# A change to a kernel

A Trainium2 kernel in Tile for eight cores. Each change is traced through the code before it is run; then its result is given, and at the end why.

## The inputs

From the reference program:

~~~python
D_MODEL = 1024
BATCH = 1
SEQ = 256
DEPTH = 2
GRID_W = 64
CTX_LEN = 256
RMS_EPS = 1e-6
N_MOD = 9
D_FF = 2816
POOL_WINDOWS = (2, 4, 8, 16)
POOL_GROUPS = len(POOL_WINDOWS)
POOL_DIM = D_MODEL // 2
POOL_GROUP_DIM = POOL_DIM // POOL_GROUPS
MLA_HEADS = D_MODEL // 128
QK_NOPE_DIM = 64
QK_ROPE_DIM = 32
QK_HEAD_DIM = QK_NOPE_DIM + QK_ROPE_DIM
V_HEAD_DIM = 64
Q_LORA_RANK = 768
KV_LORA_RANK = 256
ROPE_AXIS_DIM = QK_ROPE_DIM // 2
ROPE_THETA = 10000.0
ATTN_SCALE = 1.0 / math.sqrt(QK_HEAD_DIM)
QBLOCK = 128
AB_IN_DIM = POOL_DIM + Q_LORA_RANK + KV_LORA_RANK + QK_ROPE_DIM
AB_OUT_DIM = POOL_DIM + MLA_HEADS * V_HEAD_DIM
CONV_DIM = D_MODEL
CONV_WIDTH = 3
N_EVEN = (DEPTH + 1) // 2
N_ODD = DEPTH // 2
kernel_name = 'hybrid_pool_mla_shortconv_dit_block'
_drawn_inputs = setup_float32
def setup_float32(seed: int = 0) -> dict:
    key = jax.random.key(0)
    ks = jax.random.split(key, 24)
    def nrm(k, shape, scale):
        return jax.random.normal(k, shape, jnp.float32) * scale
    D, F = D_MODEL, D_FF
    return {
        'x': nrm(ks[0], (BATCH, SEQ, D), 1.0),
        'c': nrm(ks[1], (BATCH, D), 1.0),
        'ctx': nrm(ks[2], (BATCH, CTX_LEN, D), 1.0),
        'c_ctx': nrm(ks[3], (D,), 1.0),
        'norm_g': 1.0 + nrm(ks[4], (DEPTH, 3, D), 0.02),
        'w_mod': nrm(ks[5], (DEPTH, D, N_MOD * D), 0.5 * D ** -0.5),
        'b_mod': nrm(ks[6], (DEPTH, N_MOD * D), 0.02),
        'ffn_w_gate': nrm(ks[7], (DEPTH, 2, D, F), D ** -0.5),
        'ffn_w_up': nrm(ks[8], (DEPTH, 2, D, F), D ** -0.5),
        'ffn_w_down': nrm(ks[9], (DEPTH, 2, F, D), F ** -0.5),
        'ab_w_in': nrm(ks[10], (N_EVEN, D, AB_IN_DIM), D ** -0.5),
        'pool_w': nrm(ks[11], (N_EVEN, POOL_GROUPS, POOL_GROUP_DIM, POOL_GROUP_DIM), POOL_GROUP_DIM ** -0.5),
        'pool_scale': 1.0 + nrm(ks[12], (N_EVEN, POOL_DIM), 0.1),
        'q_norm_g': 1.0 + nrm(ks[13], (N_EVEN, Q_LORA_RANK), 0.02),
        'w_uq': nrm(ks[14], (N_EVEN, Q_LORA_RANK, MLA_HEADS * QK_HEAD_DIM), Q_LORA_RANK ** -0.5),
        'kv_norm_g': 1.0 + nrm(ks[15], (N_EVEN, KV_LORA_RANK), 0.02),
        'w_ukv': nrm(ks[16], (N_EVEN, KV_LORA_RANK, MLA_HEADS * (QK_NOPE_DIM + V_HEAD_DIM)), KV_LORA_RANK ** -0.5),
        'ab_w_out': nrm(ks[17], (N_EVEN, AB_OUT_DIM, D), AB_OUT_DIM ** -0.5),
        'conv_w_in': nrm(ks[18], (N_ODD, D, 3 * CONV_DIM), D ** -0.5),
        'conv_w': nrm(ks[19], (N_ODD, CONV_WIDTH, CONV_DIM), CONV_WIDTH ** -0.5),
        'conv_w_out': nrm(ks[20], (N_ODD, CONV_DIM, D), CONV_DIM ** -0.5),
        'final_norm_g': 1.0 + nrm(ks[21], (D,), 0.02),
    }
def setup_float32(seed=0):
    import zlib
    import numpy as np
    out = dict(_drawn_inputs(seed))
    spreads = {}
    factors = {'ctx': 4.654,
     'norm_g': 3.898,
     'q_norm_g': 8.0,
     'w_uq': 2.669,
     'kv_norm_g': 8.0,
     'final_norm_g': 2.765}
    for name, (base, spread) in spreads.items():
        noise = np.random.default_rng([zlib.crc32(name.encode()), seed]).standard_normal(out[name].shape)
        drawn = base * np.exp(spread * noise) if base else spread * noise
        out[name] = __import__('jax').numpy.asarray(drawn.astype(out[name].dtype))
    for name, factor in factors.items():
        out[name] = (out[name] * factor).astype(out[name].dtype)
    return out
def setup_inputs():
    return {k: jnp.asarray(v).astype(jnp.bfloat16) for k, v in setup_float32(0).items()}
~~~

## The kernel

This version passes the check below.

~~~python
import math
import numpy as np
import ml_dtypes
from concourse import mybir
import concourse.bass as bass
BF = mybir.dt.bfloat16
FH = mybir.dt.float16
F32 = mybir.dt.float32
I32 = mybir.dt.int32
AF = mybir.ActivationFunctionType
ALU = mybir.AluOpType
AX = mybir.AxisListType
GROUPS = [list(range(8))]
ALL = ("core_a", "core_b", "hbm")
EPS = 1e-6
SCALE = 1.0 / math.sqrt(96.0)
FB = 2
W1, W2 = 16, 8
T = 16
def input_shard_spec():
    return {
        "x": (None, ALL, None),
        "ctx": (None, ALL, None),
        "c": (None, ALL),
        "c_ctx": (ALL,),
        "w_mod": (None, ALL, None),
        "ffn_w_gate": (None, None, None, ALL),
        "ffn_w_up": (None, None, None, ALL),
        "ffn_w_down": (None, None, ALL, None),
        "pool_w": (None, ("core_a", "core_b"), None, "hbm"),
        "pool_scale": (None, ALL),
        "w_uq": (None, None, ALL),
        "w_ukv": (None, None, ALL),
        "conv_w": (None, None, ALL),
        "conv_w_out": (None, ALL, None),
    }
def _perm():
    return np.array([32 * R + 16 * h + t for h in range(2) for R in range(8) for t in range(T)])
def _rope():
    tok = np.arange(256)
    f = np.power(np.float32(10000.0), -np.arange(0, 16, 2, dtype=np.float32) / np.float32(16))
    ar = (tok // 64)[:, None].astype(np.float32) * f
    ac = (tok % 64)[:, None].astype(np.float32) * f
    cos = np.concatenate([np.cos(ar), np.cos(ar), np.cos(ac), np.cos(ac)], 1)
    sin = np.concatenate([np.sin(ar), np.sin(ar), np.sin(ac), np.sin(ac)], 1)
    return cos.astype(np.float32), sin.astype(np.float32)
def _bands():
    perm = _perm()
    out = np.zeros((4, 256, 256), np.float32)
    t = np.arange(256)
    for g, w in enumerate((2, 4, 8, 16)):
        lo = np.clip(t - w // 2, 0, 255)
        hi = np.clip(t + (w - w // 2 - 1), 0, 255)
        a = np.zeros((256, 256), np.float32)
        for i in range(256):
            a[lo[i]:hi[i] + 1, i] = 1.0 / (hi[i] - lo[i] + 1)
            a[i, i] -= 1.0
        out[g] = a[perm][:, perm]
    return np.repeat(out, 2, axis=0).reshape(8, 2, 128, 256).transpose(0, 2, 1, 3).astype(ml_dtypes.bfloat16)
def kernel(tc, ins, outs):
    E = mybir.EngineType
    with tc.manual_schedule(engines={E.PE, E.DVE, E.Activation, E.Pool, E.SP}):
        _body(tc, ins, outs)
def _body(tc, ins, outs):
    nc = tc.nc
    out = outs[0]
    P = 128
    cos, sin = _rope()
    perm = _perm()
    bf = ml_dtypes.bfloat16
    ident_d = nc.inline_tensor(np.eye(128).astype(bf), name="c_ident")
    two = np.tile(np.eye(32), (2, 2))
    sel_d = nc.inline_tensor(np.concatenate([np.tile(np.eye(T), (8, 1)), np.concatenate([two, 0 * two], 0)], 1).astype(bf), name="c_sel")
    band_d = nc.inline_tensor(_bands(), name="c_band")
    qt = np.concatenate([np.ones((64, 256), np.float32), cos.T[:, perm], sin.T[:, perm]], 0)
    kt = np.concatenate([sin.T[:, perm], cos.T[:, perm], np.zeros((64, 256), np.float32)], 0)
    tabs_d = nc.inline_tensor(np.ascontiguousarray(np.concatenate([qt, kt], 1)), name="c_tabs")
    hi = float(np.float32(EPS).astype(bf))
    eps_np = np.concatenate([np.array([[hi], [EPS - hi]]) * np.ones((2, P)), np.ones((2, P))], 1)
    eps_d = nc.inline_tensor(eps_np.astype(bf), name="c_eps")
    with tc.sbuf_pool(name="sb", bufs=1) as sb, tc.psum_pool(name="ps", bufs=1) as pp:
        V, A, TE, G = nc.vector, nc.scalar, nc.tensor, nc.gpsimd
        def tile(shape, dt, name):
            return sb.tile(list(shape), dt, name=name)
        def rot(shape, dt, name, bufs=2):
            return sb.tile(list(shape), dt, name=name, tag=name, bufs=bufs)
        def ptile(shape, dt, tag):
            return pp.tile(list(shape), dt, name="ps_" + tag, tag=tag, bufs=2 if tag in "gu" else 1)
        def after(dma, ins_):
            tc.add_manual_dep(dma.ins, ins_.ins.name, mybir.DependencyInfo(mybir.DependencyClass.Sync, mybir.DependencyReason.DATA), reason="pace")
        shared = []
        def rtile(shape, dt, name):
            t = tile(shape, dt, name)
            shared.append(t)
            return t
        NMOD = (32, 64, 24, 72)
        r_mod = [rtile([P, 8, n], F32, f"r_mod{i}") for i, n in enumerate(NMOD)]
        NU, NR = 16, 14
        r_u = [rtile([P, 8, 8, T], FH, f"r_u{i}") for i in range(NU)]
        r_p = [[rtile([P, 512], FH, f"r_p{i}_{n}") for n in range(2)] for i in range(NR)]
        r_zq = [rtile([96, 8, P], FH, f"r_zq{h}") for h in range(2)]
        r_ss = [rtile([P, 8, 1], F32, f"r_ss{h}") for h in range(2)]
        r_fin = [rtile([P, 1024], BF, f"r_fin{h}") for h in range(2)]
        nsem = 4 + NU + 2 * NR + 2 + 2 + 2
        junk = tile([P, 256], BF, "junk")
        V.memset(junk[:, 0:1], 0.0)
        warmer = tile([P, 512], BF, "warmer")
        V.memset(warmer[:], 0.0)
        ones = tile([P, P], BF, "ones")
        V.memset(ones[:], 1.0 / 1024.0)
        ones4 = tile([P, P], BF, "ones4")
        V.memset(ones4[:], 1.0 / 256.0)
        cc2 = tile([P, 2], BF, "cc2")
        A.dma_start(out=cc2[:, 0:1], in_=ins["c"][0, :].rearrange("(p o) -> p o", o=1))
        A.dma_start(out=cc2[:, 1:2], in_=ins["c_ctx"][:].rearrange("(p o) -> p o", o=1))
        A.activation(out=junk[:, 1:2], in_=junk[:, 0:1], func=AF.Silu)
        scf = tile([P, 2], F32, "scf")
        A.activation(out=scf[:], in_=cc2[:], func=AF.Silu)
        xs = rot([64, 1024], BF, "t2k", 1)
        nc.sync.dma_start(out=xs[32:64, :], in_=ins["ctx"][0])
        nc.sync.dma_start(out=xs[0:32, :], in_=ins["x"][0])
        wm0 = [rot([P, 3072], BF, "wm", 3) for k in range(3)]
        def load_mod(w, l, k, c0, c1, step=1024):
            for c in range(c0, c1, step):
                nc.sync.dma_start(out=w[:, c:c + step], in_=ins["w_mod"][l, :, k * 3072 + c:k * 3072 + c + step])
        ident = tile([P, P], BF, "ident")
        nc.sync.dma_start(out=ident[:], in_=ident_d[:, :])
        load_mod(wm0[0], 0, 0, 0, 2048)
        epsl = tile([2, 2 * P], BF, "epsl")
        nc.sync.dma_start(out=epsl[:], in_=eps_d[:, :])
        sA = tile([P, P], BF, "sA")
        nc.sync.dma_start(out=sA[0:72, :], in_=ins["b_mod"][0].rearrange("(c p) -> c p", p=P))
        nc.sync.dma_start(out=sA[72:120, :], in_=ins["norm_g"][:].rearrange("l k (c p) -> (l k c) p", p=P))
        nc.sync.dma_start(out=sA[120:128, :], in_=ins["final_norm_g"][:].rearrange("(c p) -> c p", p=P))
        sel = tile([P, 80], BF, "sel")
        def load_ffn(l, i, kk=1, dd=512):
            wg = rot([P, 8, 352], BF, "wg", FB)
            wu = rot([P, 8, 352], BF, "wu", FB)
            wd = rot([P, 3, 1024], BF, "wd", FB)
            def gen():
                for w, src in ((wg, "ffn_w_gate"), (wu, "ffn_w_up")):
                    for q in range(0, 8, kk):
                        yield nc.sync.dma_start(out=w[:, q:q + kk, :],
                                                in_=ins[src][l, i, q * P:(q + kk) * P, :].rearrange("(k p) f -> p k f", p=P))
                for c in range(0, 1024, dd):
                    for j in range(3):
                        m = P if j < 2 else 96
                        yield nc.sync.dma_start(out=wd[0:m, j, c:c + dd], in_=ins["ffn_w_down"][l, i, j * P:j * P + m, c:c + dd])
            return (wg, wu, wd), gen()
        w_a0, g_a0 = load_ffn(0, 0)
        for _ in range(16):
            next(g_a0)
        for _ in g_a0:
            pass
        load_mod(wm0[0], 0, 0, 2048, 3072, 512)
        load_mod(wm0[1], 0, 1, 0, 3072, 512)
        nc.sync.dma_start(out=sel[:], in_=sel_d[:, :])
        sB = tile([96, P], BF, "sB")
        V.memset(sB[:], 0.0)
        for a, b, src in ((0, 72, ins["b_mod"][1].rearrange("(c p) -> c p", p=P)),
                          (80, 82, ins["kv_norm_g"][0].rearrange("(c p) -> c p", p=P)), (82, 85, ins["conv_w"][0])):
            nc.sync.dma_start(out=sB[a:b, :], in_=src)
        nc.sync.dma_start(out=sB[72:80, 0:96], in_=ins["q_norm_g"][0].rearrange("(c p) -> c p", p=96))
        nc.sync.dma_start(out=sB[85:86, 0:64], in_=ins["pool_scale"][:, :])
        win = ins["ab_w_in"][0].rearrange("(k p) f -> p k f", p=P)
        w_kv = tile([P, 8, 288], BF, "w_kv")
        w_q = tile([P, 8, 96], BF, "w_q")
        w_pl = tile([P, 8, P], BF, "w_pl")
        wuq = tile([96, 8, 96], BF, "wuq")
        wukv = tile([P, 2, 128], BF, "wukv")
        tabs = tile([P, 512], F32, "tabs")
        band = tile([P, 2, 256], BF, "band")
        wpool = tile([P, 64], BF, "wpool")
        wo = tile([P, 1024], BF, "wo")
        qtab, ktab = tabs[:, 0:256], tabs[:, 256:512]
        def load_mix():
            pid = nc.sync.partition_id()
            win_q = ins["ab_w_in"][0, :, bass.ds(pid * 96 + 512, 96)].rearrange("(k p) f -> p k f", p=P)
            win_p = ins["ab_w_in"][0, :, bass.ds((pid >> 1) * 128, 128)].rearrange("(k p) f -> p k f", p=P)
            uq = ins["w_uq"][0].rearrange("(k p) f -> p k f", p=96)
            for k in range(0, 8, 2):
                nc.sync.dma_start(out=w_kv[:, k:k + 2, :], in_=win[:, k:k + 2, 1280:1568])
            nc.sync.dma_start(out=wukv[:], in_=ins["w_ukv"][0].rearrange("(k p) f -> p k f", p=P))
            for k in range(0, 8, 2):
                nc.sync.dma_start(out=w_q[:, k:k + 2, :], in_=win_q[:, k:k + 2, :])
            for k in range(0, 8, 4):
                nc.sync.dma_start(out=wuq[:, k:k + 4, :], in_=uq[:, k:k + 4, :])
            for c in range(0, 512, 256):
                nc.sync.dma_start(out=tabs[:, c:c + 256], in_=tabs_d[:, c:c + 256])
            for k in range(0, 8, 2):
                nc.sync.dma_start(out=w_pl[:, k:k + 2, :], in_=win_p[:, k:k + 2, :])
            nc.sync.dma_start(out=wpool[:], in_=ins["pool_w"][0, 0])
            nc.sync.dma_start(out=band[:], in_=band_d[bass.ds(pid, 1), :, :, :].rearrange("o p h f -> (o p) h f"))
            nc.sync.dma_start(out=wo[0:64, :], in_=ins["ab_w_out"][0, bass.ds(pid * 64 + 512, 64), :])
            nc.sync.dma_start(out=wo[64:128, :], in_=ins["ab_w_out"][0, bass.ds(pid * 64, 64), :])
            return pid
        with tc.collective(replica_groups=GROUPS, shared_outs=[t[:] for t in shared], sems=nsem) as cc:
            sems = iter(cc.sems)
            def gather(dst, src, pattern):
                s = next(sems)
                inc = cc.remote_dma_broadcast_einops(dst, src, remote_sem=s, repeat=pattern)
                cc.wait_inc(s, inc, acquire=[dst])
            def scatter(dst, src, pattern, **sizes):
                s = next(sems)
                inc = cc.remote_dma_broadcast_einops(dst, src, remote_sem=s, rearrange=pattern, sizes=sizes)
                cc.wait_inc(s, inc, acquire=[dst])
            iu, ip = iter(r_u), iter(r_p)
            FC = ((0, 128), (1, 128), (2, 96))
            t3 = lambda ap: ap.rearrange("p (r t) -> p r t", t=T)
            def bc8(ap, n=T):
                return ap.unsqueeze(2).to_broadcast([P, 8, n])
            sc = tile([P, 2, 2], FH, "sc")
            V.tensor_copy(out=sc[:, :, 0], in_=scf[:])
            V.tensor_tensor(out=sc[:, :, 1], in0=scf[:], in1=sc[:, :, 0], op=ALU.subtract)
            scv = sc[:].rearrange("p a b -> p (a b)")
            msend = [tile([P, n], F32, f"modsend{i}") for i, n in enumerate(NMOD)]
            def mod_mm(idx, w, at, cols, j0, j1, tag="u"):
                n = (j1 - j0) * cols
                pm = ptile([P, 2 * n], F32, tag)
                for j in range(j0, j1):
                    o = 2 * cols * (j - j0)
                    TE.matmul(pm[:, o:o + 2 * cols], w[:, j * P:(j + 1) * P], scv[:, 0:2 * cols], start=True, stop=True)
                V.tensor_reduce(out=msend[idx][:, at // 2:at // 2 + n], in_=pm[:].rearrange("p (n w) -> p n w", w=2), axis=AX.X, op=ALU.add)
            def mod_send(idx):
                gather(r_mod[idx][:], msend[idx][:], "R p f -> S p R f")
            def mod_sum(idx):
                md = tile([P, NMOD[idx]], F32, f"modsum{idx}")
                V.tensor_reduce(out=md[:], in_=r_mod[idx][:].rearrange("p r f -> p f r"), axis=AX.X, op=ALU.add)
                return md
            bT = {}
            SH, GS, GT = {}, {}, {}
            def ss_coef(key, l, k, m):
                mb = tile([P, 16], F32, "mb" + "%d%d%s" % key)
                V.tensor_tensor(out=mb[:], in0=m, in1=bT[l][:, k * 24:k * 24 + 16], op=ALU.add)
                gs = tile([P, 8], F32, "gs" + "%d%d%s" % key)
                V.scalar_tensor_tensor(out=gs[:], in0=mb[:, 8:16], scalar=1.0, in1=ng(l, k), op0=ALU.add, op1=ALU.mult)
                GS[key], SH[key] = gs[:], mb[:, 0:8]
            def gate_coef(key, l, k, m, mul):
                g2 = tile([P, 8], F32, "gt" + "%d%d%s" % key)
                V.tensor_tensor(out=g2[:], in0=m, in1=bT[l][:, k * 24 + 16:k * 24 + 24], op=ALU.add)
                if mul != 1.0:
                    V.tensor_scalar(out=g2[:], in0=g2[:], scalar1=mul, scalar2=None, op0=ALU.mult)
                GT[key] = g2[:]
            def rsqrt(x, shape):
                n = shape[1]
                y = rot(shape, F32, "rs%d" % n)
                V.tensor_scalar(out=y[:].bitcast(I32), in0=x.bitcast(I32), scalar1=-0.5, scalar2=1594953728.0, op0=ALU.mult, op1=ALU.add)
                r = rot(shape, F32, "rr%d" % n)
                V.tensor_tensor(out=r[:], in0=x, in1=y[:], op=ALU.mult)
                V.tensor_tensor(out=r[:], in0=r[:], in1=y[:], op=ALU.mult)
                q = rot(shape, F32, "rq%d" % n)
                V.scalar_tensor_tensor(out=q[:], in0=r[:], scalar=-2.2533052, in1=r[:], op0=ALU.add, op1=ALU.mult)
                z = rot(shape, F32, "rz%d" % n, 4)
                V.scalar_tensor_tensor(out=z[:], in0=q[:], scalar=2.2825189, in1=y[:], op0=ALU.add, op1=ALU.mult)
                return z
            def stats(h):
                sq = rot([P, 8, T], BF, "sq", 4)
                V.tensor_tensor(out=sq[:], in0=h[:], in1=h[:], op=ALU.mult)
                pms = ptile([P, T], F32, "st")
                TE.matmul(pms[:], epsl[:, 0:P], epsl[:, P:P + T], start=True, stop=False)
                for c in range(8):
                    TE.matmul(pms[:], ones[:], sq[:, c, :], start=False, stop=(c == 7))
                return pms
            def rs_b(rs):
                return rs[:].unsqueeze(1).to_broadcast([P, 8, T])
            def scaled(h, key):
                hg = rot([P, 8, T], F32, "hg")
                V.tensor_tensor(out=hg[:], in0=h[:], in1=bc8(GS[key]), op=ALU.mult)
                return hg
            def norm_tail(hg, pms, key):
                rs = rsqrt(pms[:], (P, T))
                V.tensor_tensor(out=hg[:], in0=hg[:], in1=rs_b(rs), op=ALU.mult)
                us = rot([P, 8, T], FH, "us", 4)
                V.tensor_tensor(out=us[:], in0=hg[:], in1=bc8(SH[key]), op=ALU.add)
                return send_u(us)
            def send_u(us):
                d = next(iu)
                gather(d[:].rearrange("p r c t -> p r (c t)"), us[:].rearrange("p c t -> p (c t)"), "R p f -> S p R f")
                return d
            def update(h, d, gkey):
                y = ptile([P, 8, T], F32, "y")
                for c in range(8):
                    TE.matmul(y[:, c, :], d[c // 4][:, (c % 4) * P:(c % 4 + 1) * P], sel[:, 0:T], start=True, stop=True)
                tmp = rot([P, 8, T], F32, "tmp")
                V.tensor_tensor(out=tmp[:], in0=y[:], in1=bc8(GT[gkey]), op=ALU.mult)
                V.tensor_tensor(out=h[:], in0=h[:], in1=tmp[:], op=ALU.add)
            def down(pairs, n):
                po = ptile([P, 512], F32, "o%d" % n)
                for i, (a, b) in enumerate(pairs):
                    TE.matmul(po[:], a, b[:, n * 512:(n + 1) * 512], start=(i == 0), stop=(i == len(pairs) - 1))
                return po
            def push(po, n, d, eng):
                pt = rot([P, 512], FH, "part%d" % n)
                (A.copy if eng is A else V.tensor_copy)(out=pt[:], in_=po[:])
                scatter(d[n][:], pt[:], "R (S t) f -> S (R t) f", t=T)
            class Half:
                def __init__(self, u, w):
                    self.u, (self.wg, self.wu, self.wd) = u, w
                    self.sg = rot([P, 3, P], F32, "sg")
                    self.hh = rot([P, 3, P], FH, "hh")
                def mm(self, ps, w, ch, m):
                    for k in range(8):
                        TE.matmul(t3(ps[0:m, ch, :]), w[:, k, ch * P:ch * P + m], self.u[:, :, k, :], start=(k == 0), stop=(k == 7))
                def g(self, part=None):
                    if part in (None, 0):
                        self.pg = ptile([P, 3, P], F32, "g")
                    for ch, m in FC[slice(*((None, None), (0, 2), (2, 3))[0 if part is None else part + 1])]:
                        self.mm(self.pg, self.wg, ch, m)
                    if part != 0:
                        A.activation(out=self.sg[:, 0:2, :], in_=self.pg[:, 0:2, :], func=AF.Silu)
                        self.s = A.activation(out=self.sg[0:96, 2, :], in_=self.pg[0:96, 2, :], func=AF.Silu)
                def up(self):
                    self.pu = ptile([P, 3, P], F32, "u")
                    for ch, m in FC:
                        self.mm(self.pu, self.wu, ch, m)
                    for ch, m in FC:
                        V.scalar_tensor_tensor(out=self.hh[0:m, ch, :], in0=self.pu[0:m, ch, :], scalar=1.0 / 16, in1=self.sg[0:m, ch, :],
                                               op0=ALU.mult, op1=ALU.mult)
                def down(self, n):
                    return down([(self.hh[0:m, ch, :], self.wd[0:m, ch, :]) for ch, m in FC], n)
            def warm(n, tag="g", w=P):
                d = ptile([P, 512], F32, tag)
                for _ in range(n):
                    TE.matmul(d[:, 0:w], ones[:], warmer[:, 0:w], start=True, stop=True)
            identh = tile([P, P], FH, "identh")
            px = ptile([P, 8, 64], BF, "g")
            for k in range(8):
                TE.transpose(px[:, k, :], xs[:, k * P:(k + 1) * P], ident[0:64, 0:64])
            order = (("gA", "g"), ("gB", "g"), ("hA", "h"), ("hB", "h"))
            hT = {}
            for n, s in order:
                hT[n] = tile([P, 8, T], F32, "hT_" + n)
            for i, n in ((2, "gA"), (3, "gB"), (0, "hA"), (1, "hB")):
                V.tensor_copy(out=hT[n][:], in_=px[:, :, i * T:(i + 1) * T])
            tabA = tile([P, P], F32, "tabA")
            bT[0] = tabA[:, 0:72]
            ng = lambda l, k: tabA[:, 72 + (l * 3 + k) * 8: 72 + (l * 3 + k) * 8 + 8]
            fg = tabA[:, 120:128]
            st4 = ptile([P, 4, T], F32, "st")
            sq4 = {}
            for n, s in order:
                sq4[n] = rot([P, 8, T], BF, "sq", 4)
                V.tensor_tensor(out=sq4[n][:], in0=hT[n][:], in1=hT[n][:], op=ALU.mult)
            mod_mm(0, wm0[0], 0, 2, 0, 16)
            mod_send(0)
            for i, (n, s) in enumerate(order):
                sq = sq4[n]
                TE.matmul(st4[:, i, :], epsl[:, 0:P], epsl[:, P:P + T], start=True, stop=False)
                for c in range(8):
                    TE.matmul(st4[:, i, :], ones[:], sq[:, c, :], start=False, stop=(c == 7))
            pt = ptile([P, P], BF, "y")
            TE.transpose(pt[:], sA[:], ident[:])
            rs4 = rsqrt(st4[:].rearrange("p a t -> p (a t)"), (P, 4 * T))
            V.tensor_copy(out=tabA[:], in_=pt[:])
            md0 = mod_sum(0)
            m0v = md0[:].rearrange("p (a b) -> p a b", b=2)
            u0 = {}
            for i, (n, s) in enumerate(order):
                key = (0, 0, s)
                if key not in GS:
                    ss_coef(key, 0, 0, m0v[:, :, 0 if s == "h" else 1])
                hg = scaled(hT[n], key)
                V.tensor_tensor(out=hg[:], in0=hg[:], in1=rs4[:, i * T:(i + 1) * T].unsqueeze(1).to_broadcast([P, 8, T]), op=ALU.mult)
                us = rot([P, 8, T], FH, "us", 4)
                V.tensor_tensor(out=us[:], in0=hg[:], in1=bc8(SH[key]), op=ALU.add)
                u0[n] = send_u(us)
            V.tensor_copy(out=identh[:], in_=ident[:])
            warm(6, w=512)
            H = {n: Half(u0[n], w_a0) for n, s in order}
            rp = {n: next(ip) for n, s in order}
            H["gA"].g()
            pid = load_mix()
            load_mod(wm0[2], 0, 2, 0, 3072, 512)
            w_b0, g_b0 = load_ffn(0, 1)
            for _ in g_b0:
                pass
            wm1 = [rot([P, 3072], BF, "wm", 3) for k in range(3)]
            for k in range(3):
                load_mod(wm1[k], 1, k, 0, 3072, 512)
            w_a1, g_a1 = load_ffn(1, 0)
            for _ in g_a1:
                pass
            wci = tile([P, 8, 3, P], BF, "wci")
            for j in range(3):
                for k in range(0, 8, 2):
                    nc.sync.dma_start(out=wci[:, k:k + 2, j, :], in_=ins["conv_w_in"][0, k * P:(k + 2) * P, bass.ds(pid * 128 + j * 1024, 128)]
                                      .rearrange("(k p) f -> p k f", p=P))
            wco = tile([P, 1024], BF, "wco")
            for c in (0, 512):
                nc.sync.dma_start(out=wco[:, c:c + 512], in_=ins["conv_w_out"][0, :, c:c + 512])
            w_b1, g_b1 = load_ffn(1, 1)
            for _ in g_b1:
                pass
            H["gA"].up()
            mod_mm(1, wm0[0], 0, 2, 16, 24, "y")
            mod_mm(1, wm0[1], 32, 2, 0, 24, "st")
            mod_send(1)
            tabB = tile([P, 96], F32, "tabB")
            pt = ptile([P, 96], BF, "y")
            TE.transpose(pt[:], sB[:], ident[0:96, 0:96])
            V.tensor_copy(out=tabB[:], in_=pt[:])
            bT[1] = tabB[:, 0:72]
            kvg, gq = tabB[:, 80:82], tabB[0:96, 72:80]
            H["gB"].g(0)
            push(H["gA"].down(0), 0, rp["gA"], A)
            push(H["gA"].down(1), 1, rp["gA"], V)
            H["gB"].g(1)
            H["gB"].up()
            md1 = mod_sum(1)
            m1v = md1[:].rearrange("p (a b) -> p a b", b=2)
            for si, s in ((1, "g"), (0, "h")):
                gate_coef((0, 0, s), 0, 0, m1v[:, 0:8, si], 8.0)
                ss_coef((0, 1, s), 0, 1, m1v[:, 8:24, si])
            gate_coef((0, 1, "h"), 0, 1, m1v[:, 24:32, 0], 1.0)
            wkr = tile([P, 8, 96], BF, "wkr")
            for b in range(2):
                o = 256 + 16 * b
                G.tensor_scalar(out=wkr[:, :, 16 * b:16 * b + 8], in0=w_kv[:, :, o + 8:o + 16], scalar1=-1.0, scalar2=None, op0=ALU.mult)
                G.tensor_copy(out=wkr[:, :, 16 * b + 8:16 * b + 16], in_=w_kv[:, :, o:o + 8])
                G.tensor_copy(out=wkr[:, :, 32 + 32 * b:64 + 32 * b], in_=w_kv[:, :, 256:288])
            H["hA"].g(0)
            push(H["gB"].down(0), 0, rp["gB"], A)
            push(H["gB"].down(1), 1, rp["gB"], V)
            wq = tile([96, 8, P], FH, "wq")
            G.tensor_tensor(out=wq[:, :, 0:96], in0=wuq[:], in1=gq.unsqueeze(2).to_broadcast([96, 8, 96]), op=ALU.mult)
            for b in range(2):
                o = 64 + 16 * b
                G.tensor_scalar(out=wq[:, :, 96 + 16 * b:104 + 16 * b], in0=wq[:, :, o + 8:o + 16], scalar1=-1.0, scalar2=None, op0=ALU.mult)
                G.tensor_copy(out=wq[:, :, 104 + 16 * b:112 + 16 * b], in_=wq[:, :, o:o + 8])
            H["hA"].g(1)
            H["hA"].up()
            update(hT["gA"], rp["gA"], (0, 0, "g"))
            st = stats(hT["gA"])
            hg = scaled(hT["gA"], (0, 1, "g"))
            H["hB"].g(0)
            ug = [norm_tail(hg, st, (0, 1, "g"))]
            push(H["hA"].down(0), 0, rp["hA"], A)
            push(H["hA"].down(1), 1, rp["hA"], A)
            H["hB"].g(1)
            update(hT["gB"], rp["gB"], (0, 0, "g"))
            st = stats(hT["gB"])
            hg = scaled(hT["gB"], (0, 1, "g"))
            ug.append(norm_tail(hg, st, (0, 1, "g")))
            H["hB"].up()
            update(hT["hA"], rp["hA"], (0, 0, "h"))
            push(H["hB"].down(0), 0, rp["hB"], A)
            stA = stats(hT["hA"])
            push(H["hB"].down(1), 1, rp["hB"], A)
            hg = scaled(hT["hA"], (0, 1, "h"))
            uh = [norm_tail(hg, stA, (0, 1, "h"))]
            kx = tile([P, 512], FH, "kx")
            kvt = tile([P, 4, P], FH, "kvt")
            class KV:
                def __init__(self, u, i):
                    self.u, self.i, self.cols = u, i, slice(i * P, (i + 1) * P)
                def z(self):
                    pz = ptile([P, 2, P], F32, "g")
                    for c in range(2):
                        for k in range(8):
                            TE.matmul(t3(pz[:, c, :]), w_kv[:, k, c * P:(c + 1) * P], self.u[:, :, k, :], start=(k == 0), stop=(k == 7))
                    self.sq = rot([P, 2, P], BF, "sqz")
                    A.activation(out=self.sq[:], in_=pz[:], func=AF.Square)
                    self.zk = rot([P, 2, P], FH, "zk")
                    V.tensor_tensor(out=self.zk[:], in0=pz[:], in1=kvg.unsqueeze(2).to_broadcast([P, 2, P]), op=ALU.mult)
                def ss(self):
                    ps = ptile([P, 1], F32, "st")
                    TE.matmul(ps[:], epsl[:, P:2 * P], epsl[:, 0:1], start=True, stop=False)
                    for c in range(2):
                        TE.matmul(ps[:], self.sq[:, c, :], ones4[:, 0:1], start=False, stop=(c == 1))
                    self.rs = rsqrt(ps[:], (P, 1))
                def kr(self):
                    pk = ptile([P, 2, P], F32, "u")
                    if self.i < 2:
                        for k in range(8):
                            TE.matmul(t3(pk[64:128, 0, :]), wkr[:, k, 32:96], self.u[:, :, k, :], start=(k == 0), stop=(k == 7))
                        A.copy(out=kx[64:128, self.cols], in_=pk[64:128, 0, :])
                    else:
                        for k in range(8):
                            TE.matmul(t3(pk[0:64, 1, :]), wkr[:, k, 0:64], self.u[:, :, k, :], start=(k == 0), stop=(k == 7))
                        self.kt = rot([64, P], FH, "kt")
                        V.tensor_tensor(out=self.kt[:], in0=pk[0:64, 1, :], in1=ktab[0:64, (self.i - 2) * P:(self.i - 1) * P], op=ALU.mult)
                def krs(self):
                    pk = ptile([P, P], F32, "o0")
                    TE.matmul(pk[64:128, :], sel[0:64, 16:80], self.kt[:], start=True, stop=True)
                    A.copy(out=kx[64:128, self.cols], in_=pk[64:128, :])
                def kv(self):
                    pk = ptile([P, P], F32, "o0")
                    for c in range(2):
                        TE.matmul(pk[:], self.zk[:, c, :], wukv[:, c, :], start=(c == 0), stop=(c == 1))
                    A.activation(out=kvt[:, self.i, :], in_=pk[:], func=AF.Copy, scale=self.rs[:])
                def kT(self):
                    pk = ptile([64, P], FH, "o1")
                    TE.transpose(pk[:], kvt[:, self.i, 0:64], identh[:])
                    V.tensor_copy(out=kx[0:64, self.cols], in_=pk[:])
            zp = tile([P, 2, P], FH, "zp")
            zw = tile([P, 2, 64], FH, "zw")
            def zq(h):
                pz = ptile([96, P], F32, "o0")
                for k in range(8):
                    TE.matmul(t3(pz[:]), w_q[:, k, :], uh[h][:, :, k, :], start=(k == 0), stop=(k == 7))
                zs = rot([96, P], FH, "zqs")
                A.copy(out=zs[:], in_=pz[:])
                gather(r_zq[h][:], zs[:], "R p f -> S p R f")
                sq = rot([96, P], BF, "sqq")
                A.activation(out=sq[:], in_=pz[:], func=AF.Square)
                return sq
            def ssq(h, sq):
                ps = ptile([P, 1], F32, "st")
                TE.matmul(ps[:], sq[:], ones4[0:96, 0:1], start=True, stop=True)
                sss = rot([P, 1], F32, "sss")
                V.tensor_copy(out=sss[:], in_=ps[:])
                gather(r_ss[h][:], sss[:], "R p f -> S p R f")
            def pool_z(h):
                pz = ptile([P, P], F32, "u")
                for k in range(8):
                    TE.matmul(t3(pz[:]), w_pl[:, k, :], uh[h][:, :, k, :], start=(k == 0), stop=(k == 7))
                A.copy(out=zp[:, h, :], in_=pz[:])
            def pool_w(h):
                pw = ptile([P, 64], F32, "o1")
                TE.matmul(pw[:], zp[:, h, :], wpool[:], start=True, stop=True)
                A.copy(out=zw[:, h, :], in_=pw[:])
            kv0, kv1, kv2 = KV(ug[0], 0), KV(ug[1], 1), KV(uh[0], 2)
            kv0.z()
            update(hT["hB"], rp["hB"], (0, 0, "h"))
            kv0.kr()
            stB = stats(hT["hB"])
            hg = scaled(hT["hB"], (0, 1, "h"))
            uh.append(norm_tail(hg, stB, (0, 1, "h")))
            A.activation(out=junk[:, 1:2], in_=junk[:, 0:1], func=AF.Exp)
            sqA = zq(0)
            kv1.z()
            ssq(0, sqA)
            kv1.kr()
            kv0.ss()
            kv2.z()
            kv2.kr()
            kv1.ss()
            kv0.kv()
            pool_z(0)
            kv2.ss()
            kv1.kv()
            kv0.kT()
            kv2.krs()
            mod_mm(2, wm0[2], 0, 1, 0, 24)
            mod_send(2)
            kv1.kT()
            kv2.kv()
            pool_w(0)
            kv2.kT()
            ycat = tile([P, 256], FH, "ycat")
            qx = tile([P, 256], FH, "qx")
            rsq = {}
            def q_of(h):
                pq = ptile([P, P], F32, "u")
                for c in range(8):
                    TE.matmul(pq[:], wq[:, c, :], r_zq[h][:, c, :], start=(c == 0), stop=(c == 7))
                V.tensor_tensor(out=qx[:, h * P:(h + 1) * P], in0=pq[:], in1=qtab[:, h * P:(h + 1) * P], op=ALU.mult)
            def rs_q(h):
                a = rot([P, 1], F32, "ssum")
                V.tensor_reduce(out=a[:], in_=r_ss[h][:].rearrange("p r o -> p (r o)"), axis=AX.X, op=ALU.add)
                V.tensor_scalar(out=a[:], in0=a[:], scalar1=1.0 / 3.0 / SCALE / SCALE, scalar2=EPS / SCALE / SCALE, op0=ALU.mult, op1=ALU.add)
                rsq[h] = rsqrt(a[:], (P, 1))
            s_ps, pr, ri, prT, mx = {}, {}, {}, {}, {}
            def scores(h, a, b):
                if h not in s_ps:
                    s_ps[h] = ptile([P, 512], F32, "g")
                    mx[h] = tile([P, 2], F32, f"mx{h}")
                TE.matmul(s_ps[h][:, a:b], qx[:, h * P:(h + 1) * P], kx[:, a:b], start=True, stop=True)
                o = 1 if a else 0
                V.reduce_max(out=mx[h][:, o:o + 1], in_=s_ps[h][:, a:b], axis=AX.X)
                if a:
                    V.tensor_tensor(out=mx[h][:, 0:1], in0=mx[h][:, 0:1], in1=mx[h][:, 1:2], op=ALU.max)
            def soft(h):
                nmx = tile([P, 1], F32, f"nmx{h}")
                V.scalar_tensor_tensor(out=nmx[:], in0=mx[h][:, 0:1], scalar=-1.0, in1=rsq[h][:], op0=ALU.mult, op1=ALU.mult)
                pr[h] = tile([P, 512], FH, f"pr{h}")
                sm = tile([P, 1], F32, f"sm{h}")
                A.activation(out=pr[h][:], in_=s_ps[h][:], func=AF.Exp, bias=nmx[:], scale=rsq[h][:], accum_out=sm[:])
                ri[h] = (sm, tile([P, 1], F32, f"ri{h}"))
            def prob(h):
                V.reciprocal(out=ri[h][1][:], in_=ri[h][0][:])
                V.tensor_scalar(out=pr[h][:], in0=pr[h][:], scalar1=ri[h][1][:], scalar2=None, op0=ALU.mult)
                pT = ptile([P, 4, P], FH, "u")
                for j in range(4):
                    TE.transpose(pT[:, j, :], pr[h][:, j * P:(j + 1) * P], identh[:])
                prT[h] = tile([P, 4, P], FH, f"prT{h}")
                V.tensor_copy(out=prT[h][:], in_=pT[:])
            def pv(h):
                o_ps = ptile([64, P], F32, "y")
                for j in range(4):
                    TE.matmul(o_ps[:], kvt[:, j, 64:128], prT[h][:, j, :], start=(j == 0), stop=(j == 3))
                A.copy(out=ycat[0:64, h * P:(h + 1) * P], in_=o_ps[:])
            def proj(h, eng):
                for n in range(2):
                    push(down([(ycat[:, h * P:(h + 1) * P], wo[:])], n), n, d[h], eng[n])
            kv3 = KV(uh[1], 3)
            kv3.z()
            sqB = zq(1)
            kv3.ss()
            kv3.kr()
            ssq(1, sqB)
            rs_q(0)
            q_of(0)
            scores(0, 0, 384)
            kv3.krs()
            pool_z(1)
            kv3.kv()
            pool_w(1)
            kv3.kT()
            scores(0, 384, 512)
            soft(0)
            q_of(1)
            scores(1, 0, 512)
            py = ptile([64, 256], F32, "o0")
            for h in range(2):
                TE.matmul(py[:], zw[:, h, :], band[:, h, :], start=(h == 0), stop=(h == 1))
            rs_q(1)
            soft(1)
            A.activation(out=ycat[64:128, :], in_=py[:], func=AF.Copy, scale=tabB[0:64, 85:86])
            d = [next(ip), next(ip)]
            prob(0)
            pv(0)
            prob(1)
            proj(0, (A, A))
            pv(1)
            proj(1, (A, V))
            A.activation(out=junk[:, 1:2], in_=junk[:, 0:1], func=AF.Silu)
            HN = ("hA", "hB")
            md2 = mod_sum(2)
            ss_coef((0, 2, "h"), 0, 2, md2[:, 0:16])
            gate_coef((0, 2, "h"), 0, 2, md2[:, 16:24], 8.0)
            mod_mm(3, wm1[0], 0, 1, 0, 24)
            update(hT["hA"], d[0], (0, 1, "h"))
            mod_mm(3, wm1[1], 48, 1, 0, 24)
            stA = stats(hT["hA"])
            hg = scaled(hT["hA"], (0, 2, "h"))
            us = [norm_tail(hg, stA, (0, 2, "h"))]
            update(hT["hB"], d[1], (0, 1, "h"))
            mod_mm(3, wm1[2], 96, 1, 0, 24)
            stB = stats(hT["hB"])
            hg = scaled(hT["hB"], (0, 2, "h"))
            us.append(norm_tail(hg, stB, (0, 2, "h")))
            mod_send(3)
            def late_coefs(k):
                def f():
                    md = tile([P, 24], F32, f"modsum3{k}")
                    V.tensor_reduce(out=md[:], in_=r_mod[3][:, :, k * 24:(k + 1) * 24].rearrange("p r f -> p f r"), axis=AX.X, op=ALU.add)
                    ss_coef((1, k, "h"), 1, k, md[:, 0:16])
                    gate_coef((1, k, "h"), 1, k, md[:, 16:24], 64.0 if k == 1 else 8.0)
                return f
            def ffn_stage(us, w, gkey, tail, mid=None):
                X, Y = Half(us[0], w), Half(us[1], w)
                d = [next(ip), next(ip)]
                X.g()
                X.up()
                Y.g(0)
                push(X.down(0), 0, d[0], A)
                push(X.down(1), 1, d[0], V)
                if mid:
                    mid()
                Y.g(1)
                Y.up()
                update(hT["hA"], d[0], gkey)
                push(Y.down(0), 0, d[1], A)
                st = stats(hT["hA"])
                push(Y.down(1), 1, d[1], A)
                warm(W1)
                a = tail("hA", st)
                update(hT["hB"], d[1], gkey)
                warm(W2)
                return [a, tail("hB", stats(hT["hB"]))]
            def tail_u(key):
                def f(n, st):
                    hg = scaled(hT[n], key)
                    return norm_tail(hg, st, key)
                return f
            us = ffn_stage(us, w_b0, (0, 2, "h"), tail_u((1, 0, "h")), late_coefs(0))
            us = ffn_stage(us, w_a1, (1, 0, "h"), tail_u((1, 1, "h")), late_coefs(1))
            late_coefs(2)()
            zc = tile([P, 258], F32, "zc")
            V.memset(zc[:], 0.0)
            nat = lambda ap, h: ap.rearrange("p (r h t) -> p h r t", h=2, t=T)[:, h]
            bg = tile([P, 256], F32, "bg")
            for h in range(2):
                pc = [ptile([P, P], F32, t) for t in ("g", "u", "g")]
                for j in (1, 2, 0):
                    for k in range(8):
                        TE.matmul(t3(pc[j][:]), wci[:, k, j, :], us[h][:, :, k, :], start=(k == 0), stop=(k == 7))
                cg = tile([P, P], F32, f"cg{h}")
                A.copy(out=cg[:], in_=pc[1][:])
                V.tensor_tensor(out=nat(zc[:, 1:257], h), in0=t3(pc[2][:]), in1=t3(cg[:]), op=ALU.mult)
                A.copy(out=nat(bg[:], h), in_=t3(pc[0][:]))
            yc = tile([P, 256], F32, "yc")
            V.tensor_scalar(out=yc[:], in0=zc[:, 0:256], scalar1=tabB[:, 82:83], scalar2=None, op0=ALU.mult)
            for w in (1, 2):
                V.scalar_tensor_tensor(out=yc[:], in0=zc[:, w:w + 256], scalar=tabB[:, 82 + w:83 + w], in1=yc[:], op0=ALU.mult, op1=ALU.add)
            yb = tile([P, 2, P], FH, "yb")
            d = [next(ip), next(ip)]
            for h in range(2):
                V.scalar_tensor_tensor(out=t3(yb[:, h, :]), in0=nat(yc[:], h), scalar=1.0 / 64, in1=nat(bg[:], h), op0=ALU.mult, op1=ALU.mult)
            for h in range(2):
                for n in range(2):
                    push(down([(yb[:, h, :], wco[:])], n), n, d[h], (A, V)[n])
            us = []
            for h, n in enumerate(HN):
                update(hT[n], d[h], (1, 1, "h"))
                us.append(tail_u((1, 2, "h"))(n, stats(hT[n])))
            GS["fin"] = fg
            def tail_fin(n, st):
                h = HN.index(n)
                hg = scaled(hT[n], "fin")
                rs = rsqrt(st[:], (P, T))
                fn = tile([P, 8, T], FH, f"fn{h}")
                V.tensor_tensor(out=fn[:], in0=hg[:], in1=rs_b(rs), op=ALU.mult)
                fs = tile([T, 1024], BF, f"fs{h}")
                for q, eng in ((0, A.copy), (1, V.tensor_copy)):
                    pf = ptile([T, 4, P], FH, "gu"[q])
                    for k in range(4):
                        TE.transpose(pf[:, k, :], fn[:, 4 * q + k, :], identh[:])
                    eng(out=fs[:, q * 512:(q + 1) * 512], in_=pf[:].rearrange("p a b -> p (a b)"))
                gather(r_fin[h][:], fs[:], "R t f -> S (R t) f")
                nc.sync.dma_start(out=out[0].rearrange("(r h t) d -> h r t d", h=2, t=T)[h], in_=r_fin[h][:])
            ffn_stage(us, w_b1, (1, 2, "h"), tail_fin)
~~~

## The check

Each version is built for the chip and then run in the instruction-level simulator with its race detector on. The run must end, and the outputs must be finite and agree with the reference within bounds. A version can fail by a data race, a semaphore race, a deadlock, NaN or inf, wrong values, a read of memory that it has not written, or a refusal by the build. The simulator fills memory that was never written with NaN and refuses most reads of bytes that still belong to an earlier tile. Tile gives a tile its slot at its first write; tiles of one tag take their slots in the order in which the code first writes them, while other ready work may be reordered; a deadlock over slots is found when the kernel is built. The race detector takes semaphore waits and drains, with what follows from them, as order. Queue order serves between TensorE's matmuls and transposes, except in the row-tile case below; on another engine it does not order a compute instruction's write after an earlier compute instruction's read, whatever the distance. It also counts as data races, when nothing orders them, two engines on one PSUM bank and 32-partition quadrant, reads included; two matmuls from different row tiles of one tiling mode into one bank and quadrant; and two Pool instructions in which different Q7 cores both read or both write the same 16 partitions, the cores being counted from each operand's start partition. A wait on an engine's compute instruction covers its earlier compute instructions. Most reads of SBUF or PSUM bytes last written under another tensor's name are refused, padding included.

## Change 1, to the kernel above

~~~diff
--- before.py
+++ after.py
@@ -133,7 +133,7 @@
         nc.sync.dma_start(out=sA[72:120, :], in_=ins["norm_g"][:].rearrange("l k (c p) -> (l k c) p", p=P))
         nc.sync.dma_start(out=sA[120:128, :], in_=ins["final_norm_g"][:].rearrange("(c p) -> c p", p=P))
         sel = tile([P, 80], BF, "sel")
-        def load_ffn(l, i, kk=1, dd=512):
+        def load_ffn(l, i, kk=1, dd=256):
             wg = rot([P, 8, 352], BF, "wg", FB)
             wu = rot([P, 8, 352], BF, "wu", FB)
             wd = rot([P, 3, 1024], BF, "wd", FB)
@@ -152,8 +152,8 @@
             next(g_a0)
         for _ in g_a0:
             pass
-        load_mod(wm0[0], 0, 0, 2048, 3072, 512)
-        load_mod(wm0[1], 0, 1, 0, 3072, 512)
+        load_mod(wm0[0], 0, 0, 2048, 3072, 256)
+        load_mod(wm0[1], 0, 1, 0, 3072, 384)
         nc.sync.dma_start(out=sel[:], in_=sel_d[:, :])
         sB = tile([96, P], BF, "sB")
         V.memset(sB[:], 0.0)
@@ -178,8 +178,8 @@
             win_q = ins["ab_w_in"][0, :, bass.ds(pid * 96 + 512, 96)].rearrange("(k p) f -> p k f", p=P)
             win_p = ins["ab_w_in"][0, :, bass.ds((pid >> 1) * 128, 128)].rearrange("(k p) f -> p k f", p=P)
             uq = ins["w_uq"][0].rearrange("(k p) f -> p k f", p=96)
-            for k in range(0, 8, 2):
-                nc.sync.dma_start(out=w_kv[:, k:k + 2, :], in_=win[:, k:k + 2, 1280:1568])
+            for k in range(8):
+                nc.sync.dma_start(out=w_kv[:, k, :], in_=win[:, k, 1280:1568])
             nc.sync.dma_start(out=wukv[:], in_=ins["w_ukv"][0].rearrange("(k p) f -> p k f", p=P))
             for k in range(0, 8, 2):
                 nc.sync.dma_start(out=w_q[:, k:k + 2, :], in_=win_q[:, k:k + 2, :])
@@ -241,7 +241,7 @@
                 if mul != 1.0:
                     V.tensor_scalar(out=g2[:], in0=g2[:], scalar1=mul, scalar2=None, op0=ALU.mult)
                 GT[key] = g2[:]
-            def rsqrt(x, shape):
+            def rsqrt(x, shape, V=V):
                 n = shape[1]
                 y = rot(shape, F32, "rs%d" % n)
                 V.tensor_scalar(out=y[:].bitcast(I32), in0=x.bitcast(I32), scalar1=-0.5, scalar2=1594953728.0, op0=ALU.mult, op1=ALU.add)
@@ -370,13 +370,13 @@
             rp = {n: next(ip) for n, s in order}
             H["gA"].g()
             pid = load_mix()
-            load_mod(wm0[2], 0, 2, 0, 3072, 512)
+            load_mod(wm0[2], 0, 2, 0, 3072, 384)
             w_b0, g_b0 = load_ffn(0, 1)
             for _ in g_b0:
                 pass
             wm1 = [rot([P, 3072], BF, "wm", 3) for k in range(3)]
             for k in range(3):
-                load_mod(wm1[k], 1, k, 0, 3072, 512)
+                load_mod(wm1[k], 1, k, 0, 3072, 384)
             w_a1, g_a1 = load_ffn(1, 0)
             for _ in g_a1:
                 pass
@@ -454,20 +454,15 @@
                 def __init__(self, u, i):
                     self.u, self.i, self.cols = u, i, slice(i * P, (i + 1) * P)
                 def z(self):
-                    pz = ptile([P, 2, P], F32, "g")
+                    self.pz = ptile([P, 2, P], F32, "g")
                     for c in range(2):
                         for k in range(8):
-                            TE.matmul(t3(pz[:, c, :]), w_kv[:, k, c * P:(c + 1) * P], self.u[:, :, k, :], start=(k == 0), stop=(k == 7))
+                            TE.matmul(t3(self.pz[:, c, :]), w_kv[:, k, c * P:(c + 1) * P], self.u[:, :, k, :], start=(k == 0), stop=(k == 7))
+                def zev(self):
                     self.sq = rot([P, 2, P], BF, "sqz")
-                    A.activation(out=self.sq[:], in_=pz[:], func=AF.Square)
+                    A.activation(out=self.sq[:], in_=self.pz[:], func=AF.Square)
                     self.zk = rot([P, 2, P], FH, "zk")
-                    V.tensor_tensor(out=self.zk[:], in0=pz[:], in1=kvg.unsqueeze(2).to_broadcast([P, 2, P]), op=ALU.mult)
-                def ss(self):
-                    ps = ptile([P, 1], F32, "st")
-                    TE.matmul(ps[:], epsl[:, P:2 * P], epsl[:, 0:1], start=True, stop=False)
-                    for c in range(2):
-                        TE.matmul(ps[:], self.sq[:, c, :], ones4[:, 0:1], start=False, stop=(c == 1))
-                    self.rs = rsqrt(ps[:], (P, 1))
+                    V.tensor_tensor(out=self.zk[:], in0=self.pz[:], in1=kvg.unsqueeze(2).to_broadcast([P, 2, P]), op=ALU.mult)
                 def kr(self):
                     pk = ptile([P, 2, P], F32, "u")
                     if self.i < 2:
@@ -487,11 +482,21 @@
                     pk = ptile([P, P], F32, "o0")
                     for c in range(2):
                         TE.matmul(pk[:], self.zk[:, c, :], wukv[:, c, :], start=(c == 0), stop=(c == 1))
-                    A.activation(out=kvt[:, self.i, :], in_=pk[:], func=AF.Copy, scale=self.rs[:])
+                    A.activation(out=kvt[:, self.i, :], in_=pk[:], func=AF.Copy, scale=self.rs)
                 def kT(self):
                     pk = ptile([64, P], FH, "o1")
                     TE.transpose(pk[:], kvt[:, self.i, 0:64], identh[:])
                     V.tensor_copy(out=kx[0:64, self.cols], in_=pk[:])
+            def kv_ss(*kvs):
+                n = len(kvs)
+                ps = ptile([P, n], F32, "st")
+                for i, kv in enumerate(kvs):
+                    TE.matmul(ps[:, i:i + 1], epsl[:, P:2 * P], epsl[:, 0:1], start=True, stop=False)
+                    for c in range(2):
+                        TE.matmul(ps[:, i:i + 1], kv.sq[:, c, :], ones4[:, 0:1], start=False, stop=(c == 1))
+                rs = rsqrt(ps[:], (P, n))
+                for i, kv in enumerate(kvs):
+                    kv.rs = rs[:, i:i + 1]
             zp = tile([P, 2, P], FH, "zp")
             zw = tile([P, 2, 64], FH, "zw")
             def zq(h):
@@ -521,31 +526,39 @@
                 A.copy(out=zw[:, h, :], in_=pw[:])
             kv0, kv1, kv2 = KV(ug[0], 0), KV(ug[1], 1), KV(uh[0], 2)
             kv0.z()
+            A.activation(out=junk[:, 1:2], in_=junk[:, 0:1], func=AF.Exp)
             update(hT["hB"], rp["hB"], (0, 0, "h"))
             kv0.kr()
+            kv0.zev()
+            kv1.z()
             stB = stats(hT["hB"])
             hg = scaled(hT["hB"], (0, 1, "h"))
+            sqA = zq(0)
             uh.append(norm_tail(hg, stB, (0, 1, "h")))
-            A.activation(out=junk[:, 1:2], in_=junk[:, 0:1], func=AF.Exp)
-            sqA = zq(0)
-            kv1.z()
+            kv1.zev()
+            kv1.kr()
+            kv2.z()
             ssq(0, sqA)
-            kv1.kr()
-            kv0.ss()
-            kv2.z()
+            kv2.zev()
             kv2.kr()
-            kv1.ss()
+            kv_ss(kv0, kv1)
+            mod_mm(2, wm0[2], 0, 1, 0, 24)
+            mod_send(2)
+            kv_ss(kv2)
+            kv3 = KV(uh[1], 3)
+            kv3.z()
+            sqB = zq(1)
+            kv3.zev()
             kv0.kv()
-            pool_z(0)
-            kv2.ss()
+            kv3.kr()
+            ssq(1, sqB)
+            kv_ss(kv3)
             kv1.kv()
             kv0.kT()
             kv2.krs()
-            mod_mm(2, wm0[2], 0, 1, 0, 24)
-            mod_send(2)
             kv1.kT()
             kv2.kv()
-            pool_w(0)
+            pool_z(0)
             kv2.kT()
             ycat = tile([P, 256], FH, "ycat")
             qx = tile([P, 256], FH, "qx")
@@ -557,8 +570,9 @@
                 V.tensor_tensor(out=qx[:, h * P:(h + 1) * P], in0=pq[:], in1=qtab[:, h * P:(h + 1) * P], op=ALU.mult)
             def rs_q(h):
                 a = rot([P, 1], F32, "ssum")
-                V.tensor_reduce(out=a[:], in_=r_ss[h][:].rearrange("p r o -> p (r o)"), axis=AX.X, op=ALU.add)
-                V.tensor_scalar(out=a[:], in0=a[:], scalar1=1.0 / 3.0 / SCALE / SCALE, scalar2=EPS / SCALE / SCALE, op0=ALU.mult, op1=ALU.add)
+                j8 = rot([P, 8], F32, "j8")
+                A.activation(out=j8[:], in_=r_ss[h][:].rearrange("p r o -> p (r o)"), func=AF.Copy, accum_out=a[:])
+                G.tensor_scalar(out=a[:], in0=a[:], scalar1=1.0 / 3.0 / SCALE / SCALE, scalar2=EPS / SCALE / SCALE, op0=ALU.mult, op1=ALU.add)
                 rsq[h] = rsqrt(a[:], (P, 1))
             s_ps, pr, ri, prT, mx = {}, {}, {}, {}, {}
             def scores(h, a, b):
@@ -593,28 +607,23 @@
             def proj(h, eng):
                 for n in range(2):
                     push(down([(ycat[:, h * P:(h + 1) * P], wo[:])], n), n, d[h], eng[n])
-            kv3 = KV(uh[1], 3)
-            kv3.z()
-            sqB = zq(1)
-            kv3.ss()
-            kv3.kr()
-            ssq(1, sqB)
+            kv3.krs()
             rs_q(0)
             q_of(0)
             scores(0, 0, 384)
-            kv3.krs()
+            kv3.kv()
             pool_z(1)
-            kv3.kv()
-            pool_w(1)
+            pool_w(0)
             kv3.kT()
             scores(0, 384, 512)
             soft(0)
             q_of(1)
+            rs_q(1)
             scores(1, 0, 512)
+            pool_w(1)
             py = ptile([64, 256], F32, "o0")
             for h in range(2):
                 TE.matmul(py[:], zw[:, h, :], band[:, h, :], start=(h == 0), stop=(h == 1))
-            rs_q(1)
             soft(1)
             A.activation(out=ycat[64:128, :], in_=py[:], func=AF.Copy, scale=tabB[0:64, 85:86])
             d = [next(ip), next(ip)]
~~~

### Trace

1. Hunks in order.
- `load_ffn` dd 512→256: the `wd` loads are cut finer. `load_mod` steps become 256 or 384, and `w_kv` is loaded per k.
- `rsqrt` gains `V=V`.
- `KV.z` is split: `z` keeps the matmuls (PSUM tag "g"), and `zev` takes the Square into `sqz` and the product into `zk`.
- `KV.ss` becomes `kv_ss(*kvs)` on tag "st" with shape [P, n]; `kv.rs` is a column AP, and `kv` uses `scale=self.rs`.
- The KV, zq, pool and mod_mm(2) sequence is reordered, and kv3 starts early.
- `rs_q` sums on ScalarE into `a`, with scratch `j8`, then scales on Pool.
- The later attention sequence is reordered: `kv3.krs`, `kv3.kv`, `pool_w(0)`, `rs_q(1)` and `pool_w(1)` move.

2. DMA pieces. `range(2048, 3072, 256)` gives 2048, 2304, 2560, 2816, so four pieces end at 3072. `range(0, 3072, 384)` gives 0, 384, …, 2688, eight pieces ending at 3072. For `wd`, c = 0, 256, 512, 768, with three row blocks each. `w_kv[:, k, :]` for k = 0..7 is [128, 288] against `win[:, k, 1280:1568]`, also 288 wide. All bytes stay covered.

3. `rsqrt(x, shape, V=V)`: `V` is bound before the `def`, and no call passes another engine. The arithmetic is unchanged.

4. `kv_ss` accumulation: for n = 2, column 0 runs start, c=0, c=1 (stop), and only then does column 1 start in the same bank. The second start clears the bank's bits but not its data, as the Trainium skill's PSUM page states, and column 0 receives no further matmul. The sums hold. `rs = rsqrt(ps[:], (P, n))` uses tags rs2, rr2, rq2, rz2 for n = 2 and the old n = 1 tags otherwise. `rs[:, i:i + 1]` is a [P, 1] fp32 scale, legal on ScalarE.

5. `rs_q`: ScalarE writes `j8` and `accum_out=a`, Pool scales `a` in SBUF in place, and VectorE reads `a`. There is no PSUM operand on Pool. Tile tracks these accesses and supplies the waits. It computes the same sum of eight fp32 values.

6. PSUM tag "g", two slots. First writes: kv0.z, kv1.z, kv2.z, kv3.z, s_ps[0], s_ps[1]. kv2.z needs kv0's `pz` read out, and `kv0.zev()` stands earlier. kv3.z needs kv1's `pz`, and `kv1.zev()` stands earlier. In the order of the code this tag closes.

7. SBUF tag `sqz`: `rot([P, 2, P], BF, "sqz")`, default bufs=2. kv0.sq takes slot 0, kv1.sq slot 1, kv2.sq slot 0 again. The last reader of kv0.sq is now the matmul in `kv_ss(kv0, kv1)`, which stands after `kv2.zev()`. So ScalarE's Square for kv2 waits for a later TensorE instruction. Can TensorE reach it? Ahead of it stand kv2.z, the `ssq(0, sqA)` matmul and kv2.kr. kv2.kr needs a "u" slot: kv0.kr's `A.copy` precedes this Square on ScalarE. `kv_ss(kv0, kv1)` needs "st", freed by `sss` on VectorE, which `ssq(0)` places before kv2.zev. TensorE gets there, so this wait ends.

8. SBUF tag `zk`: `self.zk = rot([P, 2, P], FH, "zk")`, also two slots. kv0.zk takes slot 0, kv1.zk slot 1, kv2.zk slot 0. The only reader of kv0.zk is `TE.matmul(pk[:], self.zk[:, c, :], wukv[:, c, :], ...)` in `kv0.kv()`, which now stands after `kv_ss(kv0, kv1)`, mod_mm(2), `kv_ss(kv2)`, `kv3.z()`, `zq(1)` and `kv3.zev()`. VectorE's `V.tensor_tensor(out=self.zk[:], ...)` in `kv2.zev()` thus waits for kv0.kv on TensorE.

9. Can TensorE reach kv0.kv while VectorE stands at kv2.zk? The body runs under `tc.manual_schedule(engines={E.PE, E.DVE, E.Activation, E.Pool, E.SP})`; with all five engines named, each queue is taken to keep the order of the code.
- TensorE runs `kv_ss(kv0, kv1)`: it fills the single "st" slot.
- mod_mm(2) takes a "u" slot (kv1.kr's, freed by an earlier `A.copy`).
- `kv_ss(kv2)` then needs "st" again. It is freed only when `rsqrt(ps[:], (P, 2))` has read `ps`, and those VectorE instructions stand after kv2.zk on VectorE.

The circle: kv2.zk (VectorE) → kv0.kv (TensorE) → `kv_ss(kv2)` ahead of it on TensorE → "st" release → `rsqrt` (VectorE) → behind kv2.zk.

10. Does the earlier code have the same circle? There kv2.z's zk also waited for kv0.kv, but only kv2.kr, kv1.ss, and TensorE work of kv0.kv itself lay between. kv1.ss needed "st" from kv0.ss, whose `rsqrt` stood on VectorE before kv2's zk. So that wait ended, and the new order breaks it.

11. Could reordering open the circle? If VectorE might run the `rsqrt` of kv0 and kv1 before kv2.zk, "st" would be freed: those instructions use different tags (rs2, rr2, rq2, rz2) and do not read kv2's data. kv0.kv's "o0" slot waits only for zq(0) and zq(1), so the circle would open. The code of `manual_schedule` is not printed, so the finding rests on its name and on all engines being listed.

12. kv3.zev repeats the pattern: kv3.zk takes kv1.zk's slot, read in `kv1.kv()`, which now follows `kv_ss(kv3)`. `kv_ss(kv3)` needs "st" from `ssq(1)`, whose VectorE copy stands behind kv3.zk. This is a second circle of the same form.

13. Remaining places. `scores(0, 0, 384)` reads kx columns 0–383: kv0 and kv1 `kr` and kv2.krs fill rows 64–127, and kT of 0, 1 and 2 fills rows 0–63, all earlier. `kv3.krs()` follows kv3.kr, and kv3.kT precedes `scores(0, 384, 512)`. `pool_w(0)` follows pool_z(0), and `pool_w(1)` follows pool_z(1) and precedes `py`. The semaphore count is unchanged, and the gather order is the same on all cores.

14. Weighing: values, coverage and operands hold. The `zk` rotation with two slots against three live tiles, closed by the one-slot "st" tag, is certain on in-order queues and is met at build. The forecast is a deadlock; the doubt left is whether the scheduler moves VectorE work.

Verdict before the run: it deadlocks (chance of passing: 14 in 100).

### Result

The version deadlocked.

~~~text
concourse.bass_interp.DeadlockException: Deadlock detected!
Tile ps_st_1259 (needed by I-1260, InstMatmult from kernel.py::494) is waiting for a slot of tag 'st' of pool 'ps' (bufs=1); all of that tag's slots are held by ps_st_1215.
Tile zk_1202 (needed by I-1203, InstTensorTensor from kernel.py::465) is waiting for a slot of tag 'zk' (without tag= or offset=, a tile's tag is its name) of pool 'sb' (bufs=2); all of that tag's slots are held by zk_1101, zk_1165.
Tile wg_574 (needed by I-577, InstDMACopy from kernel.py::143) is waiting for a slot of tag 'wg' (without tag= or offset=, a tile's tag is its name) of pool 'sb' (bufs=2); all of that tag's slots are held by wg_469, wg_527.
If the tiles on a line above must be live at the same time, raise bufs= for their tag or give some of them another tag.
Core 0, ins I-578, InstDMACopy from kernel.py::143 deadlocked waiting for instruction I-577, InstDMACopy from kernel.py::143 to start in instruction I-578
Core 0, ins I-579, InstDMACopy from kernel.py::143 deadlocked waiting for instruction I-578, InstDMACopy from kernel.py::143 to start in instruction I-579
Core 0, ins I-587, InstDMACopy from kernel.py::143 deadlocked waiting for instruction I-586, InstDMACopy from kernels/tile_own_9
~~~

## Trying a fix

Steps 8 and 9 found it: zk_1202, for I-1203, is kv2's, blocked by zk_1101 and zk_1165 of kv0 and kv1; ps_st_1259, for I-1260, is `kv_ss(kv2)`, blocked by ps_st_1215 of `kv_ss(kv0, kv1)`. Step 12's kv3 needs a fourth `zk` buffer.

~~~diff
--- before.py
+++ after.py
@@ -462,5 +462,5 @@
                     self.sq = rot([P, 2, P], BF, "sqz")
                     A.activation(out=self.sq[:], in_=self.pz[:], func=AF.Square)
-                    self.zk = rot([P, 2, P], FH, "zk")
+                    self.zk = rot([P, 2, P], FH, "zk", 4)
                     V.tensor_tensor(out=self.zk[:], in0=self.pz[:], in1=kvg.unsqueeze(2).to_broadcast([P, 2, P]), op=ALU.mult)
                 def kr(self):
~~~

Each of the four `zk` tiles gets its own slot, so no `zev` on VectorE waits for a `kv` matmul, and each `rsqrt` or `sss` copy can free "st". The two extra slots add 1024 bytes per partition; a rough sum near 206,600 stays under 208 KiB. `sqz` keeps two slots, since `kv_ss(kv0, kv1)` is reachable. Tag rz1 holds exactly four live results. The doubt left is a hidden fault in the reordered attention. Chance of passing: 87 in 100.

The patched version passed the check.

The run confirms that four `zk` slots end the deadlock; the patched version was not run on a chip. The patch cures the fault, keeps the whole change and gives up 1024 bytes of SBUF per partition. "needs a fourth `zk` buffer" goes too far: with three, kv3's product would wait for `kv0.kv()`, whose queue looks reachable, not run. "exactly four live results": rz1 gets four, but kv2's last read precedes `rs_q(0)`.

## Why change 1 failed

The check's text says that tiles of one tag are first written in code order; the messages show what each waits for, slots still held by earlier tiles. The change put `kv_ss(kv2)`, which needs "st", ahead of `kv0.kv()`, and the `rsqrt` that frees "st" behind kv2's product. The `wg` line only follows from this: the last `load_ffn(1, 1)` waits for the weights of `load_ffn(0, 1)`, whose readers stand behind the stop. In the passing kernel kv2's product also waited for `kv0.kv()`, but `kv0.ss()` with its `rsqrt` stood before `kv2.z()`. So "st" came free for `kv1.ss()`, the last "st" tile ahead of `kv0.kv()`.

On a chip. The build stops while the instructions are being ordered, so no program exists and nothing reaches a chip.

The trace in hindsight. The forecast was right, and steps 8 and 9 decided it.

Step 9 rested on a guess, that `manual_schedule` keeps each queue in code order, and step 11 left this open; the result settles it for VectorE here, which did not run the `rsqrt` of kv0 and kv1 ahead of kv2's product. Step 7's close on `sqz` holds: the message lists no wait on that tag, and the patched version passes with `sqz` still at two slots. Step 10's account of the earlier order holds.

Step 12 named a second circle, kv3's `zk` against `kv1.kv()`. It was not reached in the failing build, and the patched version lacks it, since four slots serve four tiles. Step 14's three live tiles are those wanted at the stop; kv3's, written before `kv0.kv()` in code order, makes four.

To carry over. When a reorder on in-order queues changes what stands between a producer of a rotating tile and a later reader of an older one, count the tiles written before the older one's last reader. If they outnumber the tag's slots, follow the reader's queue backwards for anything, such as a slot of another tag, that is released only behind the waiting producer.
